# PSUM accumulator selection when the Vector engine adds the FFN down-projection results into the residual

A Trainium2 kernel in raw Bass, reviewed for correctness before it was run.

## The reference

~~~python
import jax, jax.numpy as jnp
from jax import lax
import numpy as np
D_MODEL = 1024
BATCH = 1
SEQ = 512
DEPTH = 1
DEC_BATCH = 8
DEC_SEQ = 1
PAST_LEN = 4096
PAGE_SIZE = 128
D_A = D_MODEL
D_B = D_MODEL
N_MEM = 256
N_XHEADS = 4
D_XHEAD = D_MODEL // N_XHEADS
D_X = N_XHEADS * D_XHEAD
N_BRANCH = 3
K_A = 3
K_B = 31
D_FF = -(-8 * D_MODEL // (3 * 256)) * 256
SPLIT_SIZES = (D_A, D_A, D_A, D_B, D_B, D_X, N_BRANCH * D_MODEL)
D_IN = sum(SPLIT_SIZES)
EPS = 1e-6
kernel_name = "gated_branch_conv_xattn_decoder_step"
def rmsnorm(x, g):
    x32 = x.astype(jnp.float32)
    y = x32 * lax.rsqrt(jnp.mean(x32 * x32, axis=-1, keepdims=True) + EPS)
    return y.astype(x.dtype) * g
def layernorm(x, g, b):
    x32 = x.astype(jnp.float32)
    mu = jnp.mean(x32, axis=-1, keepdims=True)
    var = jnp.mean(jnp.square(x32 - mu), axis=-1, keepdims=True)
    y = (x32 - mu) * lax.rsqrt(var + EPS)
    return y.astype(x.dtype) * g + b
def causal_dwconv(buf, u, w):
    seq = jnp.concatenate([buf.astype(u.dtype), u], axis=1)
    taps = w.shape[0]
    out = lax.conv_general_dilated(
        seq, w.astype(seq.dtype)[:, None, :], window_strides=(1,), padding="VALID",
        dimension_numbers=("NWC", "WIO", "NWC"), feature_group_count=u.shape[-1])
    return out, seq[:, seq.shape[1] - (taps - 1):, :]
def mem_kv(mem, norm_mem, w_k, w_v):
    m = rmsnorm(mem, norm_mem)
    k = jnp.einsum("bmd,dhe->bmhe", m, w_k)
    v = jnp.einsum("bmd,dhe->bmhe", m, w_v)
    return k, v
def layer(x, buf_a, buf_b, mem_k, mem_v, norm_mix, w_in, b_gate, conv_a_w, w_out_a,
          conv_b_w, conv_b_bias, ln_b_g, ln_b_b, w_out_b, w_out_x, w_o,
          norm_ffn, w_ff_gate, w_ff_up, w_ff_down):
    bsz, t, _ = x.shape
    xn = rmsnorm(x, norm_mix)
    proj = xn @ w_in
    cuts = [int(c) for c in np.cumsum(SPLIT_SIZES)[:-1]]
    a_b, a_c, a_x, b_val, b_glu, q, gate_logits = jnp.split(proj, cuts, axis=-1)
    ya, new_a = causal_dwconv(buf_a, a_c * a_x, conv_a_w)
    ya = (a_b * ya) @ w_out_a
    ub = b_val * jax.nn.sigmoid(b_glu)
    yb, new_b = causal_dwconv(buf_b, ub, conv_b_w)
    yb = jax.nn.silu(layernorm(yb + conv_b_bias, ln_b_g, ln_b_b)) @ w_out_b
    qh = q.reshape(bsz, t, N_XHEADS, D_XHEAD)
    s = jnp.einsum("bthe,bmhe->bhtm", qh, mem_k.astype(qh.dtype)).astype(jnp.float32)
    p = jax.nn.softmax(s * (D_XHEAD ** -0.5), axis=-1).astype(x.dtype)
    o = jnp.einsum("bhtm,bmhe->bthe", p, mem_v.astype(x.dtype)).reshape(bsz, t, D_X)
    yx = o @ w_out_x
    g = jax.nn.sigmoid(gate_logits + b_gate).reshape(bsz, t, N_BRANCH, D_MODEL)
    merged = g[:, :, 0] * ya + g[:, :, 1] * yb + g[:, :, 2] * yx
    h = x + merged @ w_o
    hn = rmsnorm(h, norm_ffn)
    h = h + (jax.nn.silu(hn @ w_ff_gate) * (hn @ w_ff_up)) @ w_ff_down
    return h, new_a, new_b
def setup_inputs(seed: int = 0) -> dict:
    key = jax.random.key(seed)
    ks = jax.random.split(key, 32)
    f32 = jnp.float32
    def nrm(k, shape, scale):
        return jax.random.normal(k, shape, f32) * scale
    def gain(k, shape):
        return 1.0 + 0.05 * jax.random.normal(k, shape, f32)
    L = DEPTH
    return {
        "x_prompt": nrm(ks[0], (BATCH, SEQ, D_MODEL), 1.0),
        "x_sample": nrm(ks[1], (DEC_BATCH, DEC_SEQ, D_MODEL), 1.0),
        "mem_prompt": nrm(ks[2], (BATCH, N_MEM, D_MODEL), 1.0),
        "cache_mem_k": nrm(ks[3], (L, DEC_BATCH, N_MEM, N_XHEADS, D_XHEAD), 1.0),
        "cache_mem_v": nrm(ks[4], (L, DEC_BATCH, N_MEM, N_XHEADS, D_XHEAD), 1.0),
        "state_conv_a": nrm(ks[5], (L, DEC_BATCH, K_A - 1, D_A), 1.0),
        "state_conv_b": nrm(ks[6], (L, DEC_BATCH, K_B - 1, D_B), 1.0),
        "norm_mix": gain(ks[7], (L, D_MODEL)),
        "w_in": nrm(ks[8], (L, D_MODEL, D_IN), D_MODEL ** -0.5),
        "b_gate": nrm(ks[9], (L, N_BRANCH * D_MODEL), 0.1),
        "conv_a_w": nrm(ks[10], (L, K_A, D_A), K_A ** -0.5),
        "w_out_a": nrm(ks[11], (L, D_A, D_MODEL), D_A ** -0.5),
        "conv_b_w": nrm(ks[12], (L, K_B, D_B), K_B ** -0.5),
        "conv_b_bias": nrm(ks[13], (L, D_B), 0.1),
        "ln_b_g": gain(ks[14], (L, D_B)),
        "ln_b_b": nrm(ks[15], (L, D_B), 0.1),
        "w_out_b": nrm(ks[16], (L, D_B, D_MODEL), D_B ** -0.5),
        "norm_mem": gain(ks[17], (L, D_MODEL)),
        "w_k": nrm(ks[18], (L, D_MODEL, N_XHEADS, D_XHEAD), D_MODEL ** -0.5),
        "w_v": nrm(ks[19], (L, D_MODEL, N_XHEADS, D_XHEAD), D_MODEL ** -0.5),
        "w_out_x": nrm(ks[20], (L, D_X, D_MODEL), D_X ** -0.5),
        "w_o": nrm(ks[21], (L, D_MODEL, D_MODEL), D_MODEL ** -0.5),
        "norm_ffn": gain(ks[22], (L, D_MODEL)),
        "w_ff_gate": nrm(ks[23], (L, D_MODEL, D_FF), D_MODEL ** -0.5),
        "w_ff_up": nrm(ks[24], (L, D_MODEL, D_FF), D_MODEL ** -0.5),
        "w_ff_down": nrm(ks[25], (L, D_FF, D_MODEL), D_FF ** -0.5),
        "norm_final": gain(ks[26], (D_MODEL,)),
    }
def reference(x_prompt, x_sample, mem_prompt, cache_mem_k, cache_mem_v, state_conv_a,
              state_conv_b, norm_mix, w_in, b_gate, conv_a_w, w_out_a, conv_b_w,
              conv_b_bias, ln_b_g, ln_b_b, w_out_b, norm_mem, w_k, w_v, w_out_x, w_o,
              norm_ffn, w_ff_gate, w_ff_up, w_ff_down, norm_final):
    hp, hs = x_prompt, x_sample
    bp = x_prompt.shape[0]
    mk_p, mv_p, ca_p, cb_p, ca_s, cb_s = [], [], [], [], [], []
    for l in range(DEPTH):
        lp = (norm_mix[l], w_in[l], b_gate[l], conv_a_w[l], w_out_a[l], conv_b_w[l],
              conv_b_bias[l], ln_b_g[l], ln_b_b[l], w_out_b[l], w_out_x[l], w_o[l],
              norm_ffn[l], w_ff_gate[l], w_ff_up[l], w_ff_down[l])
        k_p, v_p = mem_kv(mem_prompt, norm_mem[l], w_k[l], w_v[l])
        zero_a = jnp.zeros((bp, K_A - 1, D_A), hp.dtype)
        zero_b = jnp.zeros((bp, K_B - 1, D_B), hp.dtype)
        hp, na_p, nb_p = layer(hp, zero_a, zero_b, k_p, v_p, *lp)
        hs, na_s, nb_s = layer(hs, state_conv_a[l], state_conv_b[l],
                               cache_mem_k[l], cache_mem_v[l], *lp)
        mk_p.append(k_p); mv_p.append(v_p)
        ca_p.append(na_p); cb_p.append(nb_p)
        ca_s.append(na_s); cb_s.append(nb_s)
    y_prompt = rmsnorm(hp, norm_final)
    y_sample = rmsnorm(hs, norm_final)
    return (y_prompt, y_sample, jnp.stack(mk_p), jnp.stack(mv_p), jnp.stack(ca_p),
            jnp.stack(cb_p), jnp.stack(ca_s), jnp.stack(cb_s))
_drawn_inputs = setup_inputs
def setup_inputs(seed=0):
    import zlib
    import numpy as np
    out = dict(_drawn_inputs(seed))
    spreads = {}
    factors = {'ln_b_g': 3.178}
    for name, (base, spread) in spreads.items():
        noise = np.random.default_rng([zlib.crc32(name.encode()), seed]).standard_normal(out[name].shape)
        drawn = base * np.exp(spread * noise) if base else spread * noise
        out[name] = __import__('jax').numpy.asarray(drawn.astype(out[name].dtype))
    for name, factor in factors.items():
        out[name] = (out[name] * factor).astype(out[name].dtype)
    return out
~~~

## The kernel before

This version failed with a data race:

~~~text
PsumBankConflict: PSUM bank conflict (core 0): DVE READ(acc0) and the earlier PE WRITE(acc0) both use PSUM bank 0, partitions 0-31, and nothing orders them: the earlier instruction is PE instruction #8497 and engine DVE is only synchronized with PE instructions through #8478. Two engines may not access one 2048-byte PSUM bank within the same 32-partition quadrant at the same time, reads included and whether or not their bytes overlap (here partitions 0-127 on PE and 0-127 on DVE): the bank is one single-ported RAM per partition and the hardware does not arbitrate. On trn2 the NEFF runs to completion and NRT reports TRAINIUM_NC_ERROR_TYPE_PSUM_COLLISION (NRT_EXEC_COMPLETED_WITH_ERR, code 1004), a colliding read can return corrupted data and a colliding Activation or DVE write is mostly dropped; measured for every pairing of a PE write, an Activation read or write and a DVE read or write in one block, clean across quadrants and across banks. Order the two with a semaphore wait, or put them on different banks. (neuron-cc's scheduler fences such pairs, in a pass concourse does not run; Tile serializes the accesses to each PSUM bank.)
Prior Instruction I-13248 :  PE Matmult out=[dt.float32@acc0_set:[[1024, 128], [1, 260]]] in=[dt.float32r@mid_72_set+520:[[8320, 128], [1, 260]], dt.float32r@wd_h0_63_set+256:[[2048, 128], [1, 128]]] start_tensor_calc=False stop_tensor_calc=False tile_size=(128, 128) tile_position=(0, 0) 
[cut]
~~~

Parts that the change does not touch are left out, as marked.

~~~python
import itertools
from contextlib import ExitStack
import numpy as np
import concourse.bass as bass
from concourse import mybir
P = 128
D = 1024
KT = D // P
TP, TS = 512, 8
TOK = TP + TS
HALF = TOK // 2
N_MEM, NH, DH = 256, 4, 256
K_A, K_B = 3, 31
D_FF = 2816
FT = D_FF // P
CW = 256
HK = KT // 2
EPS = 1e-6
BATCHES = ((0, 2), (2, 4), (4, 7))
PAD = K_B - 1
SLOT = PAD + TOK
SG = 2 + TOK
MA = 16
WARM, FILL = 16, (4, 6)
COL_AB, COL_AC, COL_AX, COL_BV, COL_BG, COL_Q, COL_GATE = (n * D for n in range(7))
BR_A, BR_B, BR_X = range(3)
(R_CB, R_MIX, R_BG, R_CA, R_CBIAS, R_LNG, R_LNB, R_FFN, R_MEM, R_ALL) = (
    0, 31, 32, 35, 38, 39, 40, 41, 42, 43)
PAR = R_MEM * KT
C_KV, C_B, C_Q, C_CX, C_X, C_BA, C_A, C_GB, C_OB, C_WO, C_F = (
    0, 8, 16, 20, 28, 36, 40, 48, 52, 56, 60)
PARTS = ((0, 4), (4, 6), (10, 4), (14, 8))
PAIRS = HK
SEVEN = 8
# ... lines 35 to 40 left out
ORDER = ffn_order()
S_END = len(ORDER)
S_LAST = S_END - 4
# ... lines 44 to 69 left out
SUB = (*range(C_B + 2), C_CX + 2, C_CX + 4)
OWN = C_OB + 1
def number_uses():
# ... lines 73 to 121 left out
    use("r")
    for s in range(S_LAST):
        use(f"f{s}", 2)
    for name in ("d0", "y0", "d1", "y1", "d2"):
        use(name, 2)
    return T
def decoder_step(nc, x_prompt, x_sample, mem_prompt, cache_mem_k, cache_mem_v, state_conv_a,
# ... lines 129 to 133 left out
    ALU, ACT, AX = mybir.AluOpType, mybir.ActivationFunctionType, mybir.AxisListType
    T = number_uses()
# ... lines 136 to 149 left out
    SB_ROWS = TS * PAD // 2
    xt_dram = nc.dram_tensor("xt_scratch", [P, KT, TOK], f32).ap()
# ... lines 152 to 159 left out
    CH_B = KT * CW * 4
    o_raw, o_wh, o_wl = 0, 2 * CH_B, 4 * CH_B
    o_bh = 6 * CH_B
    ACTV = KT * TOK
    BIG = 3 * ACTV
# ... lines 165 to 186 left out
    SET_B = 7 * PAIRS * P * 4
# ... lines 188 to 197 left out
    X_B = PAIRS * 7 * HALF * 4
# ... lines 199 to 212 left out
    sgB = at("sgB", [P, KT, TOK], f32, o_h)
    h_sb = at("h_sb", [P, KT, TOK], f32, o_h)
    stage = [at(f"stage{n}", [P, D], f32, o_ub + 4 * D * n if n < 8 else o_h + 4 * D * (n - 6))
             for n in range(10)]
# ... lines 217 to 281 left out
    with ctx:
        acc = [ctx.enter_context(nc.psum_tensor(f"acc{n}", [P, 2, 512], f32)) for n in range(4)]
        def sem(name):
            return ctx.enter_context(nc.semaphore(name))
# ... lines 286 to 404 left out
        block = ctx.enter_context(nc.Block())
        def halves(use):
            return acc[use % 4][:, :, 0:HALF]
        def down_slot(p, j):
            return (T["d0"] + 2 * (p % 2) + j) % 4
        def turn(c):
# ... lines 411 to 421 left out
        def last_bank(b, n):
            groups = ((2, 0, 0), (2, 1, 0), (2, 0, 1), (3, 1, 0))[2 * b + (n - 4) // 2]
            samples = (2, 1, 1) if n < 6 else (2, 1, 0)
            return tuple(acc[down_slot(p, j)][:, bank, :] for p, j, bank in (groups, samples))
        def first_use(s):
            return T[f"f{s}"] if s < S_LAST else T[f"d{s - S_LAST}"]
        def chunk_done(s):
            return first_use(s) + 2
# ... lines 430 to 432 left out
        def kept(c, rows):
            return stage[c + 2][:, 0:KT * rows].rearrange("p (k r) -> p k r", r=rows)
        def two(ap):
            return ap.rearrange("p (h t) -> p h t", h=2)
        def f(ap):
# ... lines 438 to 581 left out
        def _(act):
# ... lines 583 to 693 left out
            for p in range(4):
                u0 = T["b"] + 4 * p
                split(C_B + 2 * p + 1, 1, u0 - 1)
                for j in range(2):
                    done(u0 + j)
                    act.wait_ge(acc_read, u0)
                    nc.scalar.activation(two(sg[:, j, 2:SG]), halves(u0 + j), ACT.Sigmoid).then_inc(b_sig, 1)
                split(C_B + 2 * p + 2, 0, u0 + 1)
                if p >= 2:
# ... lines 703 to 716 left out
            def q_part(h, j):
                use = T[f"q{h}{j}"]
                done(use)
                if h and j == 0:
                    done(T[f"s{h - 1}"])
                nc.scalar.activation(two(q_hl[0][:, j, :]), halves(use), ACT.Copy).then_inc(q_hi, 1)
            for h in range(NH):
                split(C_Q + h + 1, (h + 1) % 2, T["b"] + 15 if h == 0 else T[f"q{h - 1}1"])
# ... lines 725 to 751 left out
            def c_copy(n, use):
                done(use)
                nc.scalar.activation(two(sg[:, n, 2:SG]), halves(use), ACT.Copy).then_inc(c_copied, 1)
            def sample_out(h):
                act.wait_ge(acc_read, T[f"so{h}"] + 1)
# ... lines 757 to 789 left out
            def gate_stage(t0, c0, row, sig):
                with act.Fori(0, 2) as i:
                    for p in range(2):
                        u0 = i * 8 + (t0 + 4 * p)
                        split_in_loop(i, 4, c0, 2 * p + 1, u0 - 1)
                        for j in range(2):
                            done(u0 + j)
                            act.wait_ge(acc_read, u0)
                            nc.scalar.activation(two(sg[:, j, 2:SG]), halves(t0 + 4 * p + j), ACT.Sigmoid,
                                                 bias=param(i * 4 + (2 * p + j), row)).then_inc(sig, 1)
                        split_in_loop(i, 4, c0, 2 * p + 2, u0 + 1)
# ... lines 801 to 811 left out
            def gate_b(n, use):
# ... lines 813 to 815 left out
                if n == 0:
                    act.wait_ge(ba_lo, KT)
                nc.scalar.activation(two(sgB[:, n, :]), halves(use), ACT.Sigmoid,
                                     bias=param(n, R_BG + BR_B)).then_inc(gb_sig, 1)
            def ln_square(k):
# ... lines 821 to 846 left out
            done(gb + 5)
            nc.scalar.activation(two(sg[:, 1, 0:TOK]), halves(gb + 5), ACT.Sqrt, bias=eps).then_inc(ln_root, 1)
            z_sigmoid(0)
            for k in range(1, KT):
# ... lines 851 to 863 left out
            for n in range(KT):
# ... lines 865 to 867 left out
                if n == 0:
                    act.wait_ge(m_lo, KT)
                nc.scalar.activation(hg[0][:, n, :], h_sb[:, n, :], ACT.Copy,
                                     scale=param(n, R_FFN)).then_inc(h_hi, 1)
                if n >= 2:
                    act.wait_ge(h_sum, n - 1)
                nc.scalar.activation(sg[:, n % 2, 0:TOK], h_sb[:, n, :], ACT.Square).then_inc(h_sq, 1)
            def plain_hi(s):
                c, kn = C_F + s, KT if s < 4 else PARTS[0][1]
# ... lines 877 to 898 left out
            done(T["r"])
            nc.scalar.activation(two(rms[:, :]), halves(T["r"]), ACT.Sqrt, bias=eps).then_inc(r_root, 1)
            plain_hi(2)
            norm_hi(0)
# ... lines 903 to 946 left out
            def y_square(n):
                act.wait_ge(acc_read, T[f"d{n // 2}"] + n % 2 + 1)
                if n >= 2:
                    act.wait_ge(y_hs, max(n - 2, 1))
                nc.scalar.activation(sgf[:, n % 2, :], h_sb[:, n, :], ACT.Square).then_inc(y_sq, 1)
            for s in range(5, S_END - 1):
                n, e = s + 1, s - 1
# ... lines 954 to 967 left out
                if is_up(e):
                    seven_mid_hi(e)
                if s == S_LAST:
                    act.wait_ge(acc_done, chunk_done(S_LAST - 1))
                    act.dma_start(gfin[:, :], norm_final.rearrange("(a d) -> a d", a=1).broadcast_to([P, D])) \
                        .then_inc(g_in, 16)
                if s > S_LAST:
                    for j in range(2):
                        y_square(2 * (e - S_LAST) + j)
            nc.scalar.activation(t_[:, 0:1], t_[:, 1:2], ACT.Sqrt).then_inc(table_loaded, 1)
            for part_n, (a, b, r) in enumerate(((0, HALF, 1), (HALF, TOK, 3))):
                for n in range(4, KT):
                    act.wait_ge(h_full if part_n else h_half, n - 3)
                    nc.scalar.activation(sq4[:, n - 4, a:b], h_sb[:, n, a:b], ACT.Square).then_inc(y_sq, 1)
                cols = slice(0, 2) if part_n == 0 else slice(2, 5)
                act.wait_ge(y_step, part_n + 1)
# ... lines 984 to 989 left out
        def _(dve):
            V = nc.vector
# ... lines 992 to 1167 left out
            CV = K_B + 1
            Q4 = (range(0, 12), range(12, 16), range(16, 28), range(28, CV))
            dve.wait_ge(pads, 1)
            for i in range(2):
                for p in range(2):
# ... lines 1173 to 1183 left out
                    for j in range(2):
                        n = 4 * i + 2 * p + j
                        done(u0 + 2 + j)
                        V.tensor_tensor(two(ubyb[:, n + 1, PAD:SLOT]), halves(u0 + 2 + j), two(sg[:, j, 2:SG]),
                                        ALU.mult).then_inc(acc_read, 1 if j else 3)
            conv(1, range(29, K_B))
# ... lines 1190 to 1199 left out
            def q_lo(h, j):
# ... lines 1201 to 1205 left out
                V.tensor_copy(qrep[:, h % 2, j * P:(j + 1) * P].rearrange("p (s a) -> p s a", a=MA),
                              acc[use % 4][:, 1, HALF - TS:HALF].rearrange("p (s a) -> p s a", a=1)
                              .broadcast_to([P, TS, MA])).then_inc(q_rep, 1)
                V.tensor_tensor(two(q_hl[1][:, j, :]), halves(use), two(f(q_hl[0][:, j, :])),
                                ALU.subtract).then_inc(acc_read, 1)
            def probs_lo(h, release=1):
# ... lines 1212 to 1333 left out
            for it in range(4):
# ... lines 1335 to 1349 left out
                for j in range(2):
                    use = T[f"cx{2 * it + 1}"] + j
                    done(use)
                    V.tensor_tensor(two(sg[:, j, 2:SG]), halves(use), two(sg[:, j, 2:SG]),
                                    ALU.mult).then_inc(acc_read, 1)
                for j in range(2):
# ... lines 1356 to 1377 left out
            with dve.Fori(0, 2) as i:
                for p in range(2):
# ... lines 1380 to 1382 left out
                    for j in range(2):
                        done(u0 + (2 + j))
                        dst = merged_f[:, bass.ds(i * (4 * TOK) + (2 * p + j) * TOK, TOK)]
                        V.tensor_tensor(two(dst), halves(T["x"] + 4 * p + 2 + j), two(sg[:, j, 2:SG]),
                                        ALU.mult).then_inc(acc_read, 1 if j else 3)
                        if j == 0:
# ... lines 1389 to 1393 left out
            for n in range(KT):
                done(T["ba"] + n)
                V.tensor_tensor(two(yA[:, n, :]), halves(T["ba"] + n), two(yA[:, n, :]), ALU.mult) \
                    .then_inc(acc_read, 1)
                if n:
# ... lines 1399 to 1410 left out
            for it in range(4):
# ... lines 1412 to 1419 left out
                for j in range(2):
                    n, use = 2 * it + j, u0 + 2 + j
                    done(use)
                    V.tensor_tensor(two(sg[:, j, 2:SG]), halves(use), two(sg[:, j, 2:SG]), ALU.mult) \
                        .then_inc(a_step, 1)
                    dve.wait_ge(a_step, n + 1)
# ... lines 1426 to 1433 left out
            for k in range(KT):
                ins = V.tensor_tensor(two(ubyb[:, k, 0:TOK]), two(ubyb[:, k, 0:TOK]), halves(gb), ALU.subtract)
                ins.then_inc(ln_sub, 1)
            dve.wait_ge(ln_sq, 1)
# ... lines 1438 to 1481 left out
            for n in range(KT):
                if n % 2 == 0:
                    low(C_OB + 1 + n // 2, (acc_done, ob(n)))
                done(ob(n))
                V.tensor_tensor(two(sgB[:, n, :]), halves(ob(n)), two(sgB[:, n, :]), ALU.mult) \
                    .then_inc(acc_read, 1 if n else 3)
                dve.wait_ge(acc_read, ob(n) + 1)
                V.tensor_tensor(merged[:, n, :], merged[:, n, :], sgB[:, n, :], ALU.add).then_inc(m_sum, 1)
                if n:
                    m_lo_part(n - 1)
            m_lo_part(KT - 1)
            def h_low(n):
                dve.wait_ge(h_hi, n + 1)
                V.scalar_tensor_tensor(hg[1][:, n, :], h_sb[:, n, :], param(n, R_FFN), f(hg[0][:, n, :]),
                                       ALU.mult, ALU.subtract).then_inc(g_lo, 1)
            def h_total(n):
                dve.wait_ge(h_sq, n + 1)
                if n == 0:
                    V.tensor_copy(hsum[:, :], sg[:, 0, 0:TOK]).then_inc(h_sum, 1)
                else:
                    dve.wait_ge(h_sum, n)
                    V.tensor_tensor(hsum[:, :], hsum[:, :], sg[:, n % 2, 0:TOK], ALU.add).then_inc(h_sum, 1)
            dve.wait_ge(acc_read, T["wo"])
            for n in range(KT):
                use = T["wo"] + n
                if n % 2 == 0:
                    low(C_WO + 1 + n // 2, (acc_done, use))
                done(use)
                if n % HK == 0:
                    dve.wait_ge(x_again[n // HK], 16)
                V.tensor_tensor(two(h_sb[:, n, :]), halves(use), two(xT[:, n, :]), ALU.add).then_inc(acc_read, 1)
                if n:
                    h_low(n - 1)
                if n > 1:
                    h_total(n - 2)
            h_low(KT - 1)
            h_total(KT - 2)
            h_total(KT - 1)
            def plain_low(s):
                low(C_F + s, (acc_done, chunk_done(s - 2) if s > 1 else T["r"]), KT if s < 4 else PARTS[0][1])
            def norm_parts(r):
                b = [x_f[:, r, n * HALF:(n + 1) * HALF] for n in range(7)]
                b11, t3, b21, b22, t1, t2, t4 = b
                for j in range(2):
                    V.scalar_tensor_tensor(x_f[:, r, j * TOK:(j + 1) * TOK], h_sb[:, r + j * PAIRS, :], param(r + j * PAIRS, R_FFN),
                                           rms[:, :], ALU.mult, ALU.mult).then_inc(n_step, 1)
                dve.wait_ge(n_step, 6 * r + 1)
                V.tensor_tensor(t1, b11, t3, ALU.subtract).then_inc(n_step, 1)
                dve.wait_ge(n_step, 6 * r + 3)
                V.tensor_tensor(t2, b22, t1, ALU.add).then_inc(n_step, 1)
                V.tensor_tensor(t3, t3, b22, ALU.subtract).then_inc(n_step, 1)
                dve.wait_ge(n_step, 6 * r + 4)
                V.tensor_tensor(t4, b21, t2, ALU.subtract).then_inc(n_step, 1)
            def norm_low(r):
                dve.wait_ge(n_hi, r + 1)
                V.tensor_tensor(x_l[:, r, :, :].rearrange("p b t -> p (b t)"), x_f[:, r, :],
                                f(x_h[:, r, :, :]).rearrange("p b t -> p (b t)"), ALU.subtract).then_inc(n_lo, 1)
            def gate_scaled(s):
                for j in range(2):
                    done(first_use(s) + j)
                    if s:
                        dve.wait_ge(mid_lo, j + 1)
                    V.tensor_tensor(two(sg[:, j, 0:TOK]), halves(first_use(s) + j), two(rms[:, :]), ALU.mult) \
                        .then_inc(acc_read, 1)
            def gate_again(s):
                for j in range(2):
                    dve.wait_ge(f_sig, s + j + 1)
                    V.tensor_tensor(sg[:, j, 0:TOK], sgf[:, j, :], rms[:, :], ALU.mult).then_inc(f_step, 1)
            def up_product(s):
                for j in range(2):
                    done(first_use(s) + j)
                    dve.wait_ge(f_step, s + j)
                    V.tensor_tensor(two(sg[:, j, 0:TOK]), halves(first_use(s) + j), two(sg[:, j, 0:TOK]), ALU.mult) \
                        .then_inc(acc_read, 1)
            def plain_mid_low(s):
                for j in range(2):
                    dve.wait_ge(mid_hi, s + j)
                    cols = slice(j * TOK, (j + 1) * TOK)
                    V.tensor_tensor(mid[:, s // 2, 1, cols], sg[:, j, 0:TOK], f(mid[:, s // 2, 0, cols]), ALU.subtract) \
                        .then_inc(mid_lo, 1)
            dve.wait_ge(h_sum, KT)
            plain_low(1)
            dve.wait_ge(r_root, 1)
            V.reciprocal(rms[:, :], rms[:, :]).then_inc(acc_read, 1)
            dve.wait_ge(acc_read, T["r"] + 1)
            norm_parts(0)
            gate_scaled(0)
            plain_low(2)
            norm_low(0)
            norm_parts(1)
            gate_again(0)
            norm_low(1)
            up_product(1)
            plain_low(3)
            norm_parts(2)
            plain_mid_low(1)
            gate_scaled(2)
            plain_low(4)
            norm_low(2)
            norm_parts(3)
            gate_again(2)
            up_product(3)
            plain_low(5)
            plain_mid_low(3)
            norm_low(3)
            def set_free(s):
                dve.wait_ge(acc_done, chunk_done(s - 2))
            def down_low(s):
                half = PARTS[ORDER[s][1]][1] // 2
                for h in range(2):
                    ks = slice(h * half, (h + 1) * half)
                    if h == 0:
                        set_free(s)
                    dve.wait_ge(st_hi, his(s) + h + 1)
                    V.tensor_tensor(wd_l[s % 2][:, ks, :], w_raw[:, s % 2, ks, :], f(wd_h[s % 2][:, ks, :]), ALU.subtract) \
                        .then_inc(st_lo, 1)
            def seven_sums(s):
                x, done_before = ws_f[s % 2], 3 * sevens(s)
                dve.wait_ge(w_loaded[s % 2], landed(s))
                set_free(s)
                V.tensor_tensor(x[:, 3:5, :], raw_f[:, s % 2, 0:1, :].broadcast_to([P, 2, PAIRS * P]),
                                raw_f[:, s % 2, 1:3, :], ALU.add).then_inc(st_sum, 1)
                dve.wait_ge(st_sum, done_before + 1)
                V.tensor_tensor(x[:, 5, :], x[:, 3, :], raw_f[:, s % 2, 2, :], ALU.add).then_inc(st_sum, 1)
                dve.wait_ge(st_sum, done_before + 2)
                V.tensor_tensor(x[:, 6, :], x[:, 5, :], raw_f[:, s % 2, 3, :], ALU.add).then_inc(st_sum, 1)
            def seven_low(s, n):
                dve.wait_ge(st_sum, 3 * sevens(s) + 3)
                dve.wait_ge(st_hi, his(s) + n + 1)
                blocks = slice(3 + 2 * n, 5 + 2 * n)
                V.tensor_tensor(ws_l[s % 2][:, blocks, :, :].rearrange("p b r n -> p (b r n)"),
                                ws_f[s % 2][:, blocks, :].rearrange("p b n -> p (b n)"),
                                f(ws_h[s % 2][:, blocks, :, :]).rearrange("p b r n -> p (b r n)"), ALU.subtract) \
                    .then_inc(st_lo, 1)
            def first_sums(s):
                u, k = first_use(s), sevens(s)
                m1, u2, v, _ = (cp[s % 2][:, n, :] for n in range(4))
                dve.wait_ge(acc_read, u - 2)
                dve.wait_ge(st_copy, k + 1)
                V.tensor_tensor(u2, m1, acc[u % 4][:, 1, 0:HALF], ALU.subtract).then_inc(st_uv, 1)
                dve.wait_ge(st_uv, 2 * k + 1)
                V.tensor_tensor(v, acc[(u + 1) % 4][:, 0, 0:HALF], u2, ALU.add).then_inc(st_uv, 1)
            def combine(s, out):
                u, k = first_use(s), sevens(s)
                m1, u2, v, u3 = (cp[s % 2][:, n, :] for n in range(4))
                P_, X, Y, Z = (acc[(u + n // 2) % 4][:, n % 2, 0:HALF] for n in range(4))
                dve.wait_ge(st_uv, 2 * k + 2)
                dve.wait_ge(acc_done, chunk_done(s))
                V.tensor_tensor(u3, X, u2, ALU.subtract).then_inc(comb, 1)
                if is_up(s):
                    dve.wait_ge(mid_lo, 2 * (ORDER[s][1] // 2))
                elif ups(s):
                    dve.wait_ge(f_mul, ups(s))
                V.tensor_tensor(out[:, HALF:TOK], Y, v, ALU.add)
                V.tensor_tensor(out[:, TOK + HALF:2 * TOK], X, v, ALU.subtract)
                V.tensor_tensor(out[:, 0:HALF], P_, m1, ALU.add)
                dve.wait_ge(comb, k + 1)
                V.tensor_tensor(out[:, TOK:TOK + HALF], Z, u3, ALU.add).then_inc(acc_read, 2)
            def gated(s):
                dve.wait_ge(f_silu, ups(s) + 1)
                dve.wait_ge(acc_read, chunk_done(s))
                V.tensor_tensor(up_f[:, :], up_f[:, :], gs[:, :], ALU.mult).then_inc(f_mul, 1)
            def seven_mid_low(s):
                pair = ORDER[s][1] // 2
                dve.wait_ge(mid_hi, 2 * pair + 2)
                slot = pair_slot(pair)
                V.tensor_tensor(mid[:, slot, 1, :], up_f[:, :], f(mid[:, slot, 0, :]), ALU.subtract).then_inc(mid_lo, 2)
            def down_add(s):
                p = ORDER[s][2]
                for j in range(2):
                    use = first_use(s) + j
                    done(use)
                    V.tensor_tensor(two(h_sb[:, 2 * p + j, :]), halves(use), two(h_sb[:, 2 * p + j, :]), ALU.add) \
                        .then_inc(acc_read, 1)
            for s in range(5, S_LAST + 1):
                n, e = s + 1, s - 1
                if is_up(s - 2):
                    seven_mid_low(s - 2)
                if is_seven(n):
                    seven_sums(n)
                if is_seven(e):
                    combine(e, gs if is_gate(e) else up_f)
                elif is_down(e):
                    down_add(e)
                if is_seven(s):
                    first_sums(s)
                if is_up(e):
                    gated(e)
                if s == S_LAST:
                    seven_mid_low(e)
                if is_seven(n):
                    seven_low(n, 0)
                    seven_low(n, 1)
                elif n < SEVEN:
                    plain_low(n)
                else:
                    down_low(n)
            def rows_out(p, js=(0, 1)):
                for j in js:
                    use, rows = T[f"y{p}"] + j, acc[down_slot(p, j)]
                    cols = slice((2 * p + j) * P, (2 * p + j + 1) * P)
                    done(use)
                    V.tensor_tensor(y_st[:, :, cols], rows[:, 0, :].rearrange("p (t c) -> p t c", c=P),
                                    gfin[:, cols].rearrange("p (t c) -> p t c", t=1).broadcast_to([P, 4, P]), ALU.mult)
                    V.tensor_tensor(ys_st[:, cols], rows[0:TS, 1, 0:P], gfin[0:TS, cols],
                                    ALU.mult).then_inc(acc_read, 1)
            def square_sum(n):
                dve.wait_ge(y_sq, n + 1)
                if n > 1:
                    dve.wait_ge(y_hs, n - 1)
                V.tensor_tensor(hs[:, :], sgf[:, n % 2, :], sgf[:, 0, :] if n == 1 else hs[:, :],
                                ALU.add).then_inc(y_hs, 1)
            dve.wait_ge(g_in, 16)
            down_add(S_LAST)
            down_low(S_LAST + 2)
            rows_out(0)
            square_sum(1)
            down_add(S_LAST + 1)
            rows_out(1)
            down_low(S_LAST + 3)
            def last_add(p, b):
                for j in range(2):
                    n, toks = 2 * p + j, slice(b * HALF, (b + 1) * HALF)
                    dve.wait_ge(d_full if b else d_half, n - 3)
                    V.tensor_tensor(h_sb[:, n, toks], acc[down_slot(p, j)][:, b, 0:HALF], h_sb[:, n, toks], ALU.add) \
                        .then_inc(h_full if b else h_half, 1)
                    if b and p == 3 and j == 0:
                        last_sum(1, 6)
                        last_rows(1, 4)
            sums = 0
            def last_sum(b, n):
                nonlocal sums
                toks = slice(b * HALF, (b + 1) * HALF)
                dve.wait_ge(y_sq, 4 * b + n + 1)
                dve.wait_ge(y_hs, 3 + sums)
                V.tensor_tensor(hs[:, toks], sq4[:, n - 4, toks], hs[:, toks], ALU.add).then_inc(y_hs, 1)
                sums += 1
            def last_rows(b, n0):
                dve.wait_ge(y_flip, 2 * b + (n0 - 4) // 2 + 1)
                c = slice(n0 * P, (n0 + 2) * P)
                groups, samples = last_bank(b, n0)
                V.tensor_tensor(y_st[:, 2 * b:2 * b + 2, c], groups.rearrange("p (t c) -> p t c", t=2),
                                gfin[:, c].rearrange("p (t c) -> p t c", t=1).broadcast_to([P, 2, 2 * P]), ALU.mult)
                if b:
                    V.tensor_tensor(ys_st[:, c], samples[0:TS, 0:2 * P], gfin[0:TS, c], ALU.mult)
            def last_mean(part_n, cols):
                dve.wait_ge(y_sums, part_n + 1)
                V.tensor_scalar(ssy[:, cols], acc[down_slot(3, 0)][:, 0, cols], 0.0, EPS,
                                ALU.max, ALU.add).then_inc(y_step, 1)
            def last_scale(part_n, cols):
                dve.wait_ge(y_root, part_n + 1)
                refine(ssy[:, cols], rfin[:, cols], ssy[:, 5 + cols.start:5 + cols.stop], rfin[:, cols])
                t = 2 * part_n
                for half in range(part_n + 1):
                    scaled = y_st[:, t, half * D // 2:D if part_n == 0 else (half + 1) * D // 2]
                    V.tensor_scalar(scaled, scaled, rfin[:, t:t + 1], None, ALU.mult).then_inc(y_dve, 1)
            last_add(2, 0)
            square_sum(2)
            square_sum(3)
            last_sum(0, 4)
            last_sum(0, 5)
            last_add(3, 0)
            last_sum(0, 6)
            last_rows(0, 4)
            last_rows(0, 6)
            last_mean(0, slice(0, 2))
            last_scale(0, slice(0, 2))
            last_add(2, 1)
            last_sum(1, 4)
            last_sum(1, 5)
            last_add(3, 1)
            last_rows(1, 6)
            last_mean(1, slice(2, 5))
            last_scale(1, slice(2, 5))
            V.tensor_scalar(ys_st[:, :], ys_st[:, :], rfin[0:TS, 4:5], None, ALU.mult).then_inc(y_dve, 1)
        @block.tensor
        def _(pe):
            M = nc.tensor
            def free(use):
                if not isinstance(use, int) or use >= 4:
                    pe.wait_ge(acc_read, use - 3)
            def flip(out, src):
                rows = src.shape[0]
                return M.transpose(out, src, ident[0:rows, 0:rows])
            def flip8(use, src, rows, halfway=None):
                for k in range(KT):
                    last = flip(acc[use % 4][:, k // 4, (k % 4) * P:(k % 4) * P + rows], src[0:rows, k * P:(k + 1) * P])
                    if halfway is not None and k == HK - 1:
                        last.then_inc(halfway, 1)
                last.then_inc(acc_done, 1)
            def flip8_back(use, src, cols, count):
                for k in range(KT):
                    last = flip(acc[use % 4][0:count, k // 4, (k % 4) * P:(k % 4 + 1) * P], src(k)[:, cols])
                last.then_inc(acc_done, 1)
            def tile_hi(slot, j, use, x, k_at=0, ks=KT, start=True, first_half=None, ready=None, k_first=0):
                out = acc[use % 4]
                cols = slice(j * P, (j + 1) * P)
                for k in range(k_first, ks):
                    if ready is not None:
                        pe.wait_ge(ready[0], ready[1] + k + 1)
                    if first_half is not None and k % HK == 0:
                        pe.wait_ge(w_hi, first_half(k // HK))
                    for xs in x:
                        for b in range(2):
                            last = M.matmul(out[:, b, 0:HALF], w_h[:, slot, k, cols],
                                            xs[:, k_at + k, b * HALF:(b + 1) * HALF],
                                            start=start and k == 0 and xs is x[0], stop=False)
                return last
            def tile_lo(slot, j, use, x, k_at=0, ks=KT, stop=True, loaded=None, low_by_dma=False):
                out = acc[use % 4]
                cols = slice(j * P, (j + 1) * P)
                if isinstance(loaded, int) and loaded in SUB:
                    pe.wait_ge(w_sub, subtracted(loaded))
                elif isinstance(loaded, int) and loaded < OWN or loaded is not None and low_by_dma:
                    pe.wait_ge(w_rest[slot], turn(loaded) * 16)
                elif loaded is not None:
                    pe.wait_ge(w_own, own(loaded))
                for k in range(ks):
                    for b in range(2):
                        last = M.matmul(out[:, b, 0:HALF], w_l[:, slot, k, cols],
                                        x[0][:, k_at + k, b * HALF:(b + 1) * HALF],
                                        start=False, stop=stop and k == ks - 1)
                return last
            def tile(slot, j, use, x, c=None):
                last = tile_hi(slot, j, use, x, first_half=c if c is None else (lambda s: 2 * c + s + 1))
                if j:
                    last.then_inc(hi_used, 1)
                return tile_lo(slot, j, use, x, loaded=c)
            def chunk(c, slot, use, static, x, ready=None, between=None):
                def halves_of(s):
                    if isinstance(c, int):
                        return c * 2 + (s + 1)
                    return c[0] * (2 * c[1]) + (2 * c[2] + s + 1)
                if ready is not None:
                    for j in range(2):
                        free(use + j)
                    for s, j in itertools.product(range(2), range(2)):
                        last = tile_hi(slot, j, static + j, x, k_first=s * HK, ks=(s + 1) * HK,
                                       ready=None if j else ready, first_half=None if j else halves_of)
                    if between is not None:
                        between()
                else:
                    for j in range(2):
                        free(use + j)
# ... lines 1826 to 2041 left out
            def seven(s):
# ... lines 2043 to 2045 left out
                P_, X = (acc[u % 4][:, b, 0:HALF] for b in range(2))
                Y, Z = (acc[(u + 1) % 4][:, b, 0:HALF] for b in range(2))
# ... lines 2048 to 2068 left out
            def rows_out(p):
                for j in range(2):
                    rows, n = acc[down_slot(p, j)], 2 * p + j
                    pe.wait_ge(acc_read, T[f"d{p}"] + j + 1)
                    for t in range(4):
                        flip(rows[:, 0, t * P:(t + 1) * P], h_sb[:, n, t * P:(t + 1) * P])
                    flip(rows[0:TS, 1, 0:P], h_sb[:, n, TP:TOK]).then_inc(acc_done, 1)
            def inner(part_x, k, b):
                a = k % 2 * TOK + b * HALF
                return mid[:, k // 2, part_x, a:a + HALF]
            def products(s, js, bs, ks, kinds, begin=False, end=False, low_done=None):
# ... lines 2080 to 2082 left out
                for j in js:
                    out = acc[(first_use(s) + j) % 4 if s < S_LAST else down_slot(p, j)]
                    cols = slice(j * P, (j + 1) * P)
                    for k in ks:
# ... lines 2087 to 2104 left out
            HIGH, LOW = ((0, 0), (0, 1)), ((1, 0),)
            def down(s, between=None):
                _, part, p = ORDER[s]
                k0, kn = PARTS[part]
                both, toks, all_k = (0, 1), (0, 1), range(kn)
                if s < S_LAST:
                    free(first_use(s))
                    free(first_use(s) + 1)
# ... lines 2113 to 2128 left out
                products(s, both, toks, late, (HIGH[1],), end=True, low_done=acc_done)
            for s in range(4, S_LAST + 2):
                if s == SEVEN:
                    pe.wait_ge(n_lo, PAIRS)
                if is_seven(s):
                    seven(s)
                else:
                    down(s, (lambda: rows_out(0)) if s == S_LAST + 1 else None)
            def last_flips(n, b):
                pe.wait_ge(h_full if b else h_half, max(n - 3, 2))
                groups, samples = last_bank(b, n)
                for i in range(2):
                    t, at_ = 2 * b + i, (2 * i + n % 2) * P
                    last = flip(groups[:, at_:at_ + P], h_sb[:, n, t * P:(t + 1) * P])
                if b:
                    last = flip(samples[0:TS, n % 2 * P:(n % 2 + 1) * P], h_sb[:, n, TP:TOK])
                if n % 2:
                    last.then_inc(y_flip, 1)
            def last_sums(t, count, squares, sums):
                pe.wait_ge(y_hs, sums)
                pe.wait_ge(y_sq, squares)
                for i in range(t, t + count):
                    rows = P if i < 4 else TS
                    for n, src in enumerate((hs, sq4[:, 3, :])):
                        last = M.matmul(acc[down_slot(3, 0)][0:rows, 0, i:i + 1], src[:, i * P:i * P + rows],
                                        ones[:, 0:1], start=n == 0, stop=n == 1)
                last.then_inc(y_sums, 1)
# ... lines 2156 to 2181 left out
_INS = ["x_prompt", "x_sample", "mem_prompt", "cache_mem_k", "cache_mem_v", "state_conv_a",
# ... lines 2183 to 2185 left out
_OUTS = [(1, TP, D), (TS, 1, D), (1, 1, N_MEM, NH, DH), (1, 1, N_MEM, NH, DH), (1, 1, K_A - 1, D),
         (1, 1, K_B - 1, D), (1, TS, K_A - 1, D), (1, TS, K_B - 1, D)]
def kernel(**inputs):
# ... lines 2189 to 2194 left out
    for name in _INS:
        a = _np.ascontiguousarray(inputs[name])
        arrays[f"in_{name}_dram"] = a
        args.append(nc.dram_tensor(f"in_{name}_dram", a.shape, _mybir.dt.from_np(a.dtype), kind="ExternalInput").ap())
    for i, shape in enumerate(_OUTS):
        args.append(nc.dram_tensor(f"out_{i}_dram", shape, _mybir.dt.float32, kind="ExternalOutput").ap())
# ... lines 2201 to 2204 left out
~~~

## The change

The last four down-projection chunks take their accumulators from `down_slot(p, j)`, so that a chunk's transposes can reuse that chunk's own banks while the next chunk fills the other pair. The Vector engine's residual add should follow the same placement. `down_add` therefore reads `down_slot(p, j)` from `S_LAST` on and keeps the rotating `use % 4` slot for earlier chunks. The `acc_done` and `acc_read` counts keep following the numbered uses.

~~~diff
--- before.py
+++ after.py
@@ -1650,10 +1650,10 @@
                 p = ORDER[s][2]
                 for j in range(2):
                     use = first_use(s) + j
                     done(use)
-                    V.tensor_tensor(two(h_sb[:, 2 * p + j, :]), halves(use), two(h_sb[:, 2 * p + j, :]), ALU.add) \
-                        .then_inc(acc_read, 1)
+                    V.tensor_tensor(two(h_sb[:, 2 * p + j, :]), halves(use if s < S_LAST else down_slot(p, j)),
+                                    two(h_sb[:, 2 * p + j, :]), ALU.add).then_inc(acc_read, 1)
             for s in range(5, S_LAST + 1):
                 n, e = s + 1, s - 1
                 if is_up(s - 2):
                     seven_mid_low(s - 2)
~~~

## The check

The check is the build for the chip, then a run in the instruction-level simulator with its race detector on. The run must end, and the outputs must be finite and agree with the reference within bounds. The ways it can end:

A. it passes
B. a data race: two accesses to the same memory (SBUF, PSUM or DRAM) that nothing orders, a PSUM bank conflict among them
C. a semaphore race: a wait that different increments can meet, or an increment or clear that is not ordered with a wait and can change what the wait sees
D. deadlock or hang: instructions wait on each other for ever, whether the build finds the cycle, the simulator stops, or the run times out
E. NaN or inf turns up in an output or on the way
F. wrong values: finite, but they differ from the reference by more than the check allows
G. a read of memory that was never written or still holds another tile's data, or an access out of bounds
H. the build refuses the kernel: no space, an operand or instruction that the hardware rules do not allow, or a check of the builder such as low-precision accumulation
I. the chip stops the program with an error

## The review, before the run

**What the old error says.** Let u = `T["d0"]`. `number_uses` gives y0 = u+2, d1 = u+4, y1 = u+6, d2 = u+8. `down_slot` gives d0 and d2 the pair u, u+1 (pair A), and d1 and d3 the pair u+2, u+3 (pair B), all mod 4. The old `halves(use)` for d1 gave (u+4+j) % 4, which is pair A. The reported PE write uses `wd_h0` at k=1, j=0 into acc0, which fits d2 beginning in pair A. The DVE read of acc0 is then `down_add(S_LAST + 1)` on the wrong pair. The edit moves exactly that read to pair B.

**Edited line.**
- PE writes `acc[(first_use(s) + j) % 4 if s < S_LAST else down_slot(p, j)]`, and the new read uses the same condition.
- For `S_LAST` both formulas agree.
- `halves` applies `% 4` to a number already in 0..3, and `p` is set at the top of `down_add`. Shape and dtype are unchanged.

**Pair A, in order.**
- d0 is read by `down_add(S_LAST)`.
- PE `rows_out(0)` waits for `acc_read` ≥ `T["d0"] + j + 1` before its flips.
- DVE `rows_out(0)` waits for `done(y0+j)` and reads `acc[down_slot(0, j)]`.
- d2 then needs `acc_read` ≥ u+4 = `T["d1"]`. Its wait is in omitted lines, but the old run had already started d2 in acc0 and reported no conflict with the y0 reads.

**Pair B, in order.**
- d1 is written, and `done(d1+j)` covers the new read.
- PE `rows_out(1)`, whose call is omitted, waits for `acc_read` ≥ d1+j+1. That is now the increment of the instruction that really read pair B.
- DVE `rows_out(1)` reads it after `done(y1+j)`.
- d3 must wait for `acc_read` ≥ u+8, which equals `T["d2"]`. That wait is not shown and is the least trusted place.

**Counts.** PE posts `acc_done` in the order d0, y0 (through `between`), d1, y1, two each. DVE posts `acc_read` in the same order: `down_add`, `rows_out(0)`, `down_add`, `rows_out(1)`. The edit moves neither count.

**Tail banks.**
- `last_add` reads bank b of `down_slot(p, j)` after `d_half` or `d_full`.
- Flips for n=4,5 at b=0 overwrite pair A slot 0 bank 0 after `h_half` ≥ 2. Flips for n=6,7 overwrite slot 1 bank 0 after 3 and 4.
- At b=1, n=4,5 use slot 0 bank 1, and the samples use slot 1 bank 1, after `h_full` ≥ 2.
- At b=1, n=6,7 use slot(3,1) bank 0 and slot(2,1) bank 0 after `h_full` ≥ 3. Their last readers, `last_add(3, 0)` and `last_rows(0, 6)`, come earlier in DVE order.
- `last_sums` writes slot(3,0) bank 0 after `y_hs` shows that `last_add(3, 0)` is past. The second round needs the later sums, so `last_mean(0)` has already read.
- Reads that overlap PE writes in one accumulator use the other bank. The Trainium skill's PSUM page makes the bank and quadrant the unit of collision, so these are safe.

**Hang check.** `y_sq` reaches 4 from `y_square`, 8 after half 0 and 12 after half 1; `last_sum` asks for 5, 6, 7, 9, 10, 11. `y_hs` is 3 before the tail and each `last_sum` waits for 3 plus its index. `y_flip` targets 1 to 4 match the four odd-n flips. ACT waits for `y_step` ≥ 1, which DVE posts before asking for `y_root`. No cycle appears.

**SBUF and numerics.** `sgf` is rewritten by `y_square(2)` and `y_square(3)` only after `y_hs` ≥ 1. `last_mean(1)` reads sample rows 8..127 that the M=8 matmul did not write, but earlier d3 results fill them, and `ALU.max` with 0 plus EPS bounds them. The add now takes d1's true sum, and the arithmetic is otherwise unchanged.

**Remaining doubt.** The omitted PE code for d2 and d3, and everything after the old stopping point, rest on inference. The pair of d2 matches its numbering mod 4, so the visible tail is consistent with it.

A 0.86, B 0.06, C 0.01, D 0.02, E 0.005, F 0.03, G 0.005, H 0.005, I 0.005

Forecast: A.

## The result

The version passed the check. It also gave the right result on a Trainium2 chip.

## Why

The two runs differ only in which accumulators `down_add` reads. The earlier version stopped with a PSUM bank conflict. This one passes the check and gives the right result on the chip.

**The edited read.** Let u = `T["d0"]`. `number_uses` gives `d0`, `y0`, `d1`, `y1` and `d2` two uses each, so `T["d1"]` = u+4. The old `halves(use)` took `acc[use % 4]`, that is slots u and u+1 modulo 4. `down_slot(1, j)` is `(T["d0"] + 2 * (p % 2) + j) % 4`, that is slots u+2 and u+3. PE places its products with `acc[(first_use(s) + j) % 4 if s < S_LAST else down_slot(p, j)]`. The new DVE expression uses the same condition and the same function, so writer and reader now agree for every `s`.

**What the old message fits.** The PE write has weight offset 256, which is `k` = 1 with `j` = 0, and its `mid` offset of 520 is the odd half of a pair. The pair that the old line read for `d1` is the one that PE gives to `d0` and `d2`, and `d0` is already covered by `done` when the DVE adds it. The weight buffer `wd_h0`, by the `wd_h[s % 2]` in `down_low`, points to an even `s`, and `d0` and `d2` share a parity that `d1` and `d3` do not. The writer is therefore `d2`, filling the pair that `y0` had released, while the DVE read that pair for `d1`. Even without the conflict report, the old line would have added something other than the sums of `d1`.

**Pair of `d0` and `d2`.** `d0` is read by `down_add(S_LAST)`. PE transposes into the pair after `pe.wait_ge(acc_read, T[f"d{p}"] + j + 1)`. DVE reads the transposes after `done(use)`. `d2` may start at `acc_read` = u+4, which the second increment of `rows_out(0)` provides.

**Pair of `d1` and `d3`.** `done(use)` with `d1` orders the new read after the products. The increment that lets the `y1` transposes overwrite the pair is now attached to the instruction that really read it. Before, that increment vouched for a read of another pair. `d3` needs u+8, which the second increment of `rows_out(1)` provides.

**Counts.** `acc_done` and `acc_read` go by numbered uses, not by slots. The edit changes the operand and leaves `done(use)` and `.then_inc(acc_read, 1)` alone, so no wait target moved.

**Tail.** In `last_flips`, each half waits on `h_half` or `h_full` at 2, 3 and 4, and `last_bank` picks banks whose readers are past. Flips for `n` = 4 and 5 at `b` = 0 go to bank 0 of `down_slot(2, 0)`, while `last_add(2, 1)` reads bank 1 of it. `last_sums` writes into `down_slot(3, 0)` only after `y_hs` reaches the value it is given.

**Slips that would break it.** Using `down_slot(p, j)` for every `s` would part from PE's `first_use(s) + j` in any earlier chunk where the two differ modulo 4. Passing the slot number to `done` would make the wait far too weak. Either could lose the order or the values; neither was run.

**Not settled.** PE's waits before `d2` and `d3` stand in lines that are left out. The pass covers them as a whole but does not show which line does it. No run with a wait removed is shown.

## On a chip

The run on a Trainium2 chip gave the right result, so little stays open for this version. A simulator pass alone would leave open state it may not start from: by the Trainium skill's PSUM page, data and written-bits persist from the previous kernel on a core, and a collision there is reported as status 1004. This rests on that page and on the stated chip result.

## The review in hindsight

The forecast of A was right. The deciding step was working out both slot formulas with numbers: "The old `halves(use)` for d1 gave (u+4+j) % 4, which is pair A." Together with the matching condition in PE's `products`, that showed the edit moves the one misplaced read and nothing else.

The second useful step was to check that the counts are indexed by use and not by slot, so that the wait targets stayed valid. The review also named the waits before `d2` and `d3` as unseen and used the old run as partial evidence for `d2`, which was a fair inference.

One point was left short. The review matched the PE write to `d2` from `wd_h0`, `k` = 1, `j` = 0 and acc0, but it did not use the parity in the buffer name, which `d0` and `d2` share and `d1` and `d3` do not; with the parity of `S_LAST`, which stands on a left-out line, that makes the identification firmer.

## What to carry to other kernels

When a buffer's placement rule changes, list every engine's access to it and evaluate the index on both sides for each stage; here one reader still used `use % 4` after the writer had moved to `down_slot`. Semaphore counts that go by use number can be correct while the operand names another slot, and then the increment releases memory that its instruction did not read. A PSUM conflict report can therefore call for a corrected operand rather than another wait, so decode the reported offsets into loop indices first.
